# Triangular inverse moved onto a fixed two-bank PSUM tile, with its input gathered during the products step

A Trainium2 kernel in Tile, reviewed for correctness before it was run.

## The reference

~~~python
import jax, jax.numpy as jnp
from jax import lax
import numpy as np
D_MODEL = 1024
BATCH = 1
SEQ = 512
DEPTH = 2
GROUP_W = D_MODEL // 2
HEAD_DIM = 64
N_HEADS = GROUP_W // HEAD_DIM
D_MIX = 3 * GROUP_W
NORM_EPS = 1e-6
DECAY_LORA = 64
ICL_LORA = 64
RWKV_IN = 3 * GROUP_W + DECAY_LORA + ICL_LORA
GN_EPS = 64e-5
CONV_W = 4
LRU_C = 8.0
Q_LORA = D_MODEL // 4
KV_LORA = D_MODEL // 8
QK_NOPE = 64
QK_ROPE = 32
V_DIM = HEAD_DIM
ROPE_BASE = 10000.0
Q_BLOCK = 128
SPLITS = (RWKV_IN, GROUP_W, GROUP_W, GROUP_W, Q_LORA, KV_LORA, QK_ROPE, GROUP_W)
D_IN = RWKV_IN + GROUP_W + GROUP_W + GROUP_W + Q_LORA + KV_LORA + QK_ROPE + GROUP_W
kernel_name = "hybrid_rwkv7_rglru_mla_heads"
def _split_points(sizes):
    pts, acc = [], 0
    for s in sizes[:-1]:
        acc += s
        pts.append(acc)
    return pts
def rms_norm(x, g, eps=NORM_EPS):
    xf = x.astype(jnp.float32)
    y = xf * lax.rsqrt(jnp.mean(xf * xf, axis=-1, keepdims=True) + eps)
    return (y * g.astype(jnp.float32)).astype(x.dtype)
def token_shift(u):
    return jnp.pad(u[:, :-1], ((0, 0), (1, 0), (0, 0)))
def rwkv7_mix(u, mu, w0, w2, a0, a2, k_k, k_a, r_k, lnx_g, lnx_b):
    B, T, _ = u.shape
    u = u.astype(jnp.float32)
    u = u + mu * (token_shift(u) - u)
    r, k, v, wl, al = jnp.split(u, _split_points((GROUP_W, GROUP_W, GROUP_W, DECAY_LORA, ICL_LORA)), axis=-1)
    log_w = -jax.nn.softplus(-(w0 + jnp.tanh(wl) @ w2)) - 0.5
    decay = jnp.exp(-jnp.exp(log_w))
    a = jax.nn.sigmoid(a0 + al @ a2)
    heads = lambda t: t.reshape(B, T, N_HEADS, HEAD_DIM)
    kk = heads(k * k_k)
    kk = kk / jnp.maximum(jnp.sqrt(jnp.sum(kk * kk, axis=-1, keepdims=True)), 1e-12)
    k = k * (1.0 + (a - 1.0) * k_a)
    r_h, w_h, k_h, v_h, a_h = heads(r), heads(decay), heads(k), heads(v), heads(a)
    b_h = kk * a_h
    def step(S, inp):
        r_t, w_t, k_t, v_t, kk_t, b_t = inp
        sa = jnp.einsum('bhij,bhj->bhi', S, kk_t)
        S = S * w_t[:, :, None, :] - sa[..., None] * b_t[:, :, None, :] + v_t[..., None] * k_t[:, :, None, :]
        return S, jnp.einsum('bhij,bhj->bhi', S, r_t)
    xs = tuple(jnp.swapaxes(t, 0, 1) for t in (r_h, w_h, k_h, v_h, kk, b_h))
    S0 = jnp.zeros((B, N_HEADS, HEAD_DIM, HEAD_DIM), jnp.float32)
    _, y = lax.scan(step, S0, xs)
    y = jnp.swapaxes(y, 0, 1)
    mean = jnp.mean(y, axis=-1, keepdims=True)
    var = jnp.mean(jnp.square(y - mean), axis=-1, keepdims=True)
    y = ((y - mean) * lax.rsqrt(var + GN_EPS)).reshape(B, T, GROUP_W) * lnx_g + lnx_b
    bonus = jnp.sum(r_h * k_h * r_k, axis=-1, keepdims=True) * v_h
    return y + bonus.reshape(B, T, GROUP_W)
def rglru_mix(u, conv_w, conv_b, ga_w, ga_b, gx_w, gx_b, lam):
    B, T, _ = u.shape
    uf = u.astype(jnp.float32)
    up = jnp.pad(uf, ((0, 0), (CONV_W - 1, 0), (0, 0)))
    xc = conv_b + sum(up[:, j:j + T] * conv_w[j] for j in range(CONV_W))
    xb = xc.reshape(B, T, N_HEADS, HEAD_DIM)
    gate_r = jax.nn.sigmoid(jnp.einsum('bthi,hij->bthj', xb, ga_w).reshape(B, T, GROUP_W) + ga_b)
    gate_i = jax.nn.sigmoid(jnp.einsum('bthi,hij->bthj', xb, gx_w).reshape(B, T, GROUP_W) + gx_b)
    log_a = -LRU_C * gate_r * jax.nn.softplus(-lam)
    a = jnp.exp(log_a)
    bx = jnp.sqrt(-jnp.expm1(2.0 * log_a)) * (gate_i * xc)
    def combine(lhs, rhs):
        a_l, b_l = lhs
        a_r, b_r = rhs
        return a_l * a_r, a_r * b_l + b_r
    _, h = lax.associative_scan(combine, (a, bx), axis=1)
    return h
def apply_rope(x, cos, sin):
    half = x.shape[-1] // 2
    x1, x2 = x[..., :half], x[..., half:]
    return jnp.concatenate([x1 * cos - x2 * sin, x1 * sin + x2 * cos], axis=-1)
def mla_mix(q_lat, kv_lat, k_rope, q_norm_g, w_uq, kv_norm_g, w_ukv, cos, sin):
    B, T, _ = q_lat.shape
    q = (rms_norm(q_lat, q_norm_g) @ w_uq).reshape(B, T, N_HEADS, QK_NOPE + QK_ROPE)
    q_nope, q_rope = q[..., :QK_NOPE], q[..., QK_NOPE:]
    kv = (rms_norm(kv_lat, kv_norm_g) @ w_ukv).reshape(B, T, N_HEADS, QK_NOPE + V_DIM)
    k_nope, v = kv[..., :QK_NOPE], kv[..., QK_NOPE:]
    q_rope = apply_rope(q_rope, cos[:, None, :], sin[:, None, :])
    k_rope = apply_rope(k_rope, cos, sin)
    scale = (QK_NOPE + QK_ROPE) ** -0.5
    nb = T // Q_BLOCK
    qn_b = jnp.swapaxes(q_nope.reshape(B, nb, Q_BLOCK, N_HEADS, QK_NOPE), 0, 1)
    qr_b = jnp.swapaxes(q_rope.reshape(B, nb, Q_BLOCK, N_HEADS, QK_ROPE), 0, 1)
    k_pos = jnp.arange(T)
    def block(args):
        qn, qr, start = args
        s = jnp.einsum('bqhd,bkhd->bhqk', qn, k_nope) + jnp.einsum('bqhr,bkr->bhqk', qr, k_rope)
        s = s.astype(jnp.float32) * scale
        q_pos = start + jnp.arange(Q_BLOCK)
        s = jnp.where(k_pos[None, :] <= q_pos[:, None], s, -jnp.inf)
        p = jax.nn.softmax(s, axis=-1).astype(v.dtype)
        return jnp.einsum('bhqk,bkhd->bqhd', p, v)
    o = lax.map(block, (qn_b, qr_b, jnp.arange(nb) * Q_BLOCK))
    return jnp.swapaxes(o, 0, 1).reshape(B, T, GROUP_W)
def setup_inputs(seed: int = 0) -> dict:
    key = jax.random.key(seed)
    ks = jax.random.split(key, 32)
    f32 = jnp.float32
    nrm = lambda k, shape, fan_in: jax.random.normal(k, shape, f32) * (fan_in ** -0.5)
    gain = lambda k, shape: 1.0 + 0.02 * jax.random.normal(k, shape, f32)
    small = lambda k, shape: 0.01 * jax.random.normal(k, shape, f32)
    u_lam = jax.random.uniform(ks[21], (DEPTH, GROUP_W), f32, 0.9, 0.999)
    a_lam = u_lam ** (1.0 / LRU_C)
    return {
        'x': jax.random.normal(ks[0], (BATCH, SEQ, D_MODEL), f32),
        'ln_g': gain(ks[1], (DEPTH, D_MODEL)),
        'w_in': nrm(ks[2], (DEPTH, D_MODEL, D_IN), D_MODEL),
        'rwkv_mu': jax.random.uniform(ks[3], (DEPTH, RWKV_IN), f32),
        'rwkv_w0': jax.random.uniform(ks[4], (DEPTH, GROUP_W), f32, -6.0, 1.0),
        'rwkv_w2': nrm(ks[5], (DEPTH, DECAY_LORA, GROUP_W), DECAY_LORA),
        'rwkv_a0': 0.1 * jax.random.normal(ks[6], (DEPTH, GROUP_W), f32),
        'rwkv_a2': nrm(ks[7], (DEPTH, ICL_LORA, GROUP_W), ICL_LORA),
        'rwkv_k_k': 0.85 + 0.05 * jax.random.normal(ks[8], (DEPTH, GROUP_W), f32),
        'rwkv_k_a': 1.0 + 0.05 * jax.random.normal(ks[9], (DEPTH, GROUP_W), f32),
        'rwkv_r_k': 0.1 * jax.random.normal(ks[10], (DEPTH, N_HEADS, HEAD_DIM), f32),
        'rwkv_lnx_g': gain(ks[11], (DEPTH, GROUP_W)),
        'rwkv_lnx_b': small(ks[12], (DEPTH, GROUP_W)),
        'lru_conv_w': nrm(ks[13], (DEPTH, CONV_W, GROUP_W), CONV_W),
        'lru_conv_b': small(ks[14], (DEPTH, GROUP_W)),
        'lru_ga_w': nrm(ks[15], (DEPTH, N_HEADS, HEAD_DIM, HEAD_DIM), HEAD_DIM),
        'lru_ga_b': small(ks[16], (DEPTH, GROUP_W)),
        'lru_gx_w': nrm(ks[17], (DEPTH, N_HEADS, HEAD_DIM, HEAD_DIM), HEAD_DIM),
        'lru_gx_b': small(ks[18], (DEPTH, GROUP_W)),
        'lru_lam': jnp.log(a_lam) - jnp.log1p(-a_lam),
        'lru_out_g': gain(ks[19], (DEPTH, GROUP_W)),
        'mla_q_norm_g': gain(ks[20], (DEPTH, Q_LORA)),
        'mla_w_uq': nrm(ks[22], (DEPTH, Q_LORA, N_HEADS * (QK_NOPE + QK_ROPE)), Q_LORA),
        'mla_kv_norm_g': gain(ks[23], (DEPTH, KV_LORA)),
        'mla_w_ukv': nrm(ks[24], (DEPTH, KV_LORA, N_HEADS * (QK_NOPE + V_DIM)), KV_LORA),
        'mla_out_g': gain(ks[25], (DEPTH, GROUP_W)),
        'w_out': nrm(ks[26], (DEPTH, D_MIX, D_MODEL), D_MIX),
        'final_g': gain(ks[27], (D_MODEL,)),
    }
def reference(x, ln_g, w_in, rwkv_mu, rwkv_w0, rwkv_w2, rwkv_a0, rwkv_a2, rwkv_k_k, rwkv_k_a, rwkv_r_k,
              rwkv_lnx_g, rwkv_lnx_b, lru_conv_w, lru_conv_b, lru_ga_w, lru_ga_b, lru_gx_w, lru_gx_b, lru_lam,
              lru_out_g, mla_q_norm_g, mla_w_uq, mla_kv_norm_g, mla_w_ukv, mla_out_g, w_out, final_g):
    T = x.shape[1]
    half = QK_ROPE // 2
    inv_freq = ROPE_BASE ** (-jnp.arange(half, dtype=jnp.float32) * 2.0 / QK_ROPE)
    ang = jnp.arange(T, dtype=jnp.float32)[:, None] * inv_freq[None, :]
    cos, sin = jnp.cos(ang), jnp.sin(ang)
    pts = _split_points(SPLITS)
    h = x
    for l in range(DEPTH):
        xn = rms_norm(h, ln_g[l])
        proj = xn @ w_in[l]
        u_a, z_a, u_b, z_b, q_lat, kv_lat, k_rope, z_c = jnp.split(proj, pts, axis=-1)
        y_a = rwkv7_mix(u_a, rwkv_mu[l], rwkv_w0[l], rwkv_w2[l], rwkv_a0[l], rwkv_a2[l], rwkv_k_k[l],
                        rwkv_k_a[l], rwkv_r_k[l], rwkv_lnx_g[l], rwkv_lnx_b[l]).astype(h.dtype)
        y_b = rms_norm(rglru_mix(u_b, lru_conv_w[l], lru_conv_b[l], lru_ga_w[l], lru_ga_b[l], lru_gx_w[l],
                                 lru_gx_b[l], lru_lam[l]), lru_out_g[l]).astype(h.dtype)
        y_c = rms_norm(mla_mix(q_lat, kv_lat, k_rope, mla_q_norm_g[l], mla_w_uq[l], mla_kv_norm_g[l],
                               mla_w_ukv[l], cos, sin), mla_out_g[l]).astype(h.dtype)
        y = jnp.concatenate([y_a * jax.nn.silu(z_a), y_b * jax.nn.silu(z_b), y_c * jax.nn.silu(z_c)], axis=-1)
        h = h + y @ w_out[l]
    return rms_norm(h, final_g)
_drawn_inputs = setup_inputs
def setup_inputs(seed=0):
    import zlib
    import numpy as np
    out = dict(_drawn_inputs(seed))
    spreads = {}
    factors = {'rwkv_a0': 2.811,
     'rwkv_k_k': 3.285,
     'rwkv_lnx_g': 6.437,
     'rwkv_lnx_b': 8.0,
     'lru_ga_b': 8.0,
     'lru_gx_b': 8.0,
     'lru_out_g': 6.324,
     'mla_q_norm_g': 7.491,
     'mla_kv_norm_g': 4.392,
     'mla_out_g': 6.368,
     'final_g': 3.12}
    for name, (base, spread) in spreads.items():
        noise = np.random.default_rng([zlib.crc32(name.encode()), seed]).standard_normal(out[name].shape)
        drawn = base * np.exp(spread * noise) if base else spread * noise
        out[name] = __import__('jax').numpy.asarray(drawn.astype(out[name].dtype))
    for name, factor in factors.items():
        out[name] = (out[name] * factor).astype(out[name].dtype)
    return out
~~~

## The kernel before

This version passed the check below.

Parts that the change does not touch are left out, as marked.

~~~python
from contextlib import ExitStack
import concourse.bass as bass
import concourse.tile as tile
from concourse import mybir
from concourse._compat import with_exitstack
F32 = mybir.dt.float32
F32R = mybir.dt.float32r
BF16 = mybir.dt.bfloat16
I32 = mybir.dt.int32
AF = mybir.ActivationFunctionType
ALU = mybir.AluOpType
AX = mybir.AxisListType
PSUM = bass.MemoryType.PSUM
T = 512
D = 1024
DEPTH = 2
NH = 8
EPS = 1e-6
GN_EPS = 64e-5
LAT = 416
NEG = -1e30
EH = 0.6065306597126334
_VEC = [
# ... lines 24 to 26 left out
VO = {}
# ... lines 28 to 31 left out
NV = _o
_CST = [("ident", 128), ("amask", 128), ("cen", 128)]
CO = {}
# ... lines 35 to 38 left out
NCST = _o
@with_exitstack
def body(ctx, tc, x, wc, wl, wo, w2a2, gagx, wuq, wukv, vec, ln_g, fin_g, cst, out, depth=DEPTH):
    nc = tc.nc
    V, A, G = nc.vector, nc.scalar, nc.gpsimd
    P1 = ctx.enter_context(tc.tile_pool(name="p1", bufs=1))
    SB = ctx.enter_context(tc.tile_pool(name="sb", bufs=1))
    PS = ctx.enter_context(tc.tile_pool(name="ps", bufs=1, space=PSUM))
    DR = ctx.enter_context(tc.tile_pool(name="dr", bufs=1, space=bass.MemoryType.DRAM))
    cnt = [0]
    QS, QH = "sssssussussu", "sssus,ssssu,uuu,u sssus,ssssu,uuu,u sssus,ssssu,uuu,u u,uuu,uu,uuuuuuuu"
    BN = (2, 2, 0, 0)
    ORD1 = "M0 L0 L1 C0 M1 C1 P0 L2 O0 M2 U1 O1 C2 U2 P1 L3 M3 C3 U0 P2 O2"
    ORD2 = "G0 U3 G1 P3 G2 Z0 Z1 O3 G3 X0 f4 Z2 f0 f1 J0 f2 J1 K0 f3 V0 K1 V1 f5 V2 V3"
    ORD3 = "B0 H0 H1 H2 H3 A3 H4 H5 H6 H7 N0 A2 B1 g0 g1 R0 t0 t6 t1 t2 t4 Y0 t5 t3 t7 T0 g2 g3 T1"
    LO = "0ig12uw3yvcm"
    Q1 = "aoooottttaaaooookvvqvkqvkqkqqqqq"
    WA, WB, WC, WD = 4, 2, 2, 5
    def tl(tag, shape, dt=F32, bufs=1):
        cnt[0] += 1
        return SB.tile(list(shape), dt, tag=tag, name=f"{tag}_{cnt[0]}", bufs=bufs)
    def g2(shape=(128, 512)):
        return tl("g2", shape, F32, bufs=11)
    def c2(shape=(128, 512), dt=F32):
        return tl("c2", shape, dt, bufs=7)
    def c4(shape, dt=F32):
        return tl("c4", shape, dt, bufs=10)
    def c8(shape):
        return tl("c8", shape, F32, bufs=1)
    def am(shape):
        return tl("am", shape, F32, bufs=2)
    def sm(shape):
        return tl("sm", shape, F32, bufs=24)
    def ps(shape=(128, 512)):
        cnt[0] += 1
        return PS.tile(list(shape), F32, tag="ps", name=f"ps_{cnt[0]}", bufs=2)
    def ck(shape=(128, 512)):
        cnt[0] += 1
        return PS.tile(list(shape), F32, tag="ck", name=f"ck_{cnt[0]}", bufs=2)
    def acc(shape=(128, 512)):
        cnt[0] += 1
        return PS.tile(list(shape), F32, tag="acc", name=f"acc_{cnt[0]}", bufs=4)
    def spill():
        cnt[0] += 1
        return DR.tile([128, 512], F32, name=f"dr_{cnt[0]}")
    last = [None]
    cur = [None]
    SETS = {"S": "sigmoid_and_others", "E": "natural_log_exp_and_others", "Q": "sqrt_and_others"}
    NOSYNC = mybir.DependencyInfo(mybir.DependencyClass.NoSync, mybir.DependencyReason.DATA)
    def chained(ins):
        ins = getattr(ins, "ins", ins)
        if last[0] is not None:
            tc.add_manual_dep(ins, last[0].name, NOSYNC, reason="table order")
        last[0] = ins
    PE = nc.tensor
    def act(out, in_, func, **kw):
        st = {AF.Sigmoid: "S", AF.Tanh: "S", AF.Sqrt: "Q"}.get(func, "E")
        if cur[0] != st:
            chained(A.preload_act_table_set(SETS[st]))
            cur[0] = st
        chained(A.activation(out=out, in_=in_, func=func, **kw))
    def copy(out, in_, **kw):
        i = A.activation(out=out, in_=in_, func=AF.Copy, **kw)
        return getattr(i, "ins", i)
    C = P1.tile([128, NCST], F32, name="C")
    xv = x.rearrange("(n p) d -> p n d", p=128)
    hsrc = {(tt, n): xv[:, tt, n * 512:(n + 1) * 512] for tt in range(4) for n in range(2)}
    h, hss, hg, xn = {}, {}, {}, {}
    def norm_gains(g):
        gb = c4([128, D])
        nc.sync.dma_start(out=gb, in_=g.partition_broadcast(128))
        return gb
    def x_load(tt):
        h[tt] = c4([128, D])
        for n in range(2):
            nc.sync.dma_start(out=h[tt][:, n * 512:(n + 1) * 512], in_=hsrc[tt, n])
    vecs = P1.tile([128, DEPTH, NV], F32, name="vecs")
    cmk = g2([128, 2, 128])
    raws, gb0 = {}, c4([128, D])
    def raw_weights(j, hf):
        raws[j, hf] = tl("wr", [128, 512], F32, bufs=3)
        nc.sync.dma_start(out=raws[j, hf], in_=wc[0, j, :, 4 * hf:4 * hf + 4, :].rearrange("p k c -> p (k c)"))
    loads = {
        "i": lambda: nc.sync.dma_start(out=C[:, 0:128], in_=cst[:, 0:128]),
# ... lines 123 to 130 left out
    for t in LO:
        x_load(int(t)) if t.isdigit() else loads[t]()
    def cc(n):
        return C[:, CO[n][0]:CO[n][1]]
    ident, amask, cen = cc("ident"), cc("amask"), cc("cen")
    bones = P1.tile([128, 128], F32R, name="bones")
    cmask = P1.tile([128, 128], F32, name="cmask")
    ones2 = P1.tile([128, 2], F32, name="ones2")
    G.memset(ones2, 1.0)
    smask = P1.tile([128, 8, 64], F32, name="smask")
    G.memset(smask, 1.0)
    G.memset(smask[:, :, 0:1], 0.0)
    omu = P1.tile([128, DEPTH, 13], F32, name="omu")
    def rsqrt(ms, shape, tag=None):
        y, t = [tl(tag, shape, bufs=2) if tag else sm(shape) for _ in range(2)]
        V.tensor_scalar(out=y.bitcast(I32), in0=ms.bitcast(I32), scalar1=1, scalar2=None, op0=ALU.logical_shift_right)
        V.tensor_scalar(out=y.bitcast(I32), in0=y.bitcast(I32), scalar1=-1.0, scalar2=float(0x5F3759DF), op0=ALU.mult, op1=ALU.add)
# ... lines 148 to 154 left out
    def split(src, H, L, eng_l=None):
        copy(H, src)
        return (eng_l or V).tensor_tensor(out=L, in0=src, in1=f(H), op=ALU.subtract)
    behind, hc = [], {}
    wn = [0]
    wmod = [4]
    def weights(src, n=512, raw=None):
        if raw is None:
            raw = tl("wr", [128, n], F32, bufs=3)
            nc.sync.dma_start(out=raw, in_=src)
        H = tl("wH", [128, n], F32R, bufs=4)
        L = tl("wL", [128, n], F32R, bufs=4)
        wn[0] += 1
        i = copy(H, raw)
        if behind:
            tc.add_manual_dep(i, behind.pop(0).name, NOSYNC, reason="issue order")
        (V if wn[0] % wmod[0] == 0 else G).tensor_tensor(out=L, in0=raw, in1=f(H), op=ALU.subtract)
        return H, L
    def mm3(o, a, b, start, stop):
        PE.matmul(o, a[0], b[0], start=start, stop=False)
        PE.matmul(o, a[0], b[1], start=False, stop=False)
        PE.matmul(o, a[1], b[0], start=False, stop=stop)
    def h_half(tt, n):
        if n == 0:
# ... lines 179 to 181 left out
    def h_rstd(tt):
        ms = sm([128, 1])
        V.scalar_tensor_tensor(out=ms, in0=hss[tt][:, 0:1], scalar=EPS, in1=hss[tt][:, 1:2], op0=ALU.add, op1=ALU.add)
        return rsqrt_ln(ms, [128, 1])
    def rsqrt_ln(ms, shape):
        y, t = sm(shape), sm(shape)
        act(y, ms, AF.Ln)
        act(y, y, AF.Exp, scale=-0.5)
# ... lines 190 to 193 left out
    sp8 = P1.tile([128, DEPTH, 4], F32, name="sp8")
    nsp8 = P1.tile([128, DEPTH, 4], F32, name="nsp8")
# ... lines 196 to 218 left out
    def norm_tile(l, tt):
# ... lines 220 to 222 left out
        for j in range(2):
            p = ps([128, 4, 128])
            if l == 0:
                s = slice(512 * j, 512 * j + 512)
                src = g2()
                V.scalar_tensor_tensor(out=src, in0=h[tt][:, s], scalar=rs, in1=gb[:, s], op0=ALU.mult, op1=ALU.mult)
            else:
                src = hg[tt, j]
                V.tensor_scalar(out=src, in0=src, scalar1=rs, scalar2=None, op0=ALU.mult)
            for k in range(4):
                PE.transpose(p[:, k, :], src[:, k * 128:(k + 1) * 128], ident)
            xh = xH[:, 4 * j:4 * j + 4, c]
            hc[tt] = copy(xh, p)
            i = V.tensor_tensor(out=xL[:, 4 * j:4 * j + 4, c], in0=p, in1=f(xh), op=ALU.subtract)
        return i
    ov = out.rearrange("(n p) d -> p n d", p=128)
    def final_tile(tt):
        rs = h_rstd(tt)
        for n in range(2):
            y = hg[tt, n]
            if n:
                V.tensor_scalar(out=y, in0=y, scalar1=rs, scalar2=None, op0=ALU.mult)
            else:
                copy(y, y, scale=rs)
            (nc.sync, nc.scalar)[n].dma_start(out=ov[:, tt, n * 512:(n + 1) * 512], in_=y)
    def one_layer(l):
# ... lines 249 to 254 left out
        def proj(j, halves=False):
            if halves:
                o = acc()
                W = [weights(wc[l, j, :, 4 * hf:4 * hf + 4, :].rearrange("p k c -> p (k c)"), raw=raws.pop((j, hf), None)) for hf in range(2)]
# ... lines 259 to 269 left out
        def proj_parts(j):
            o = acc()
            def part(hf):
                H, L = weights(wc[l, j, :, 4 * hf:4 * hf + 4, :].rearrange("p k c -> p (k c)"))
                for k in range(4):
                    s = slice(k * 128, (k + 1) * 128)
                    kk = 4 * hf + k
                    mm3(o, (H[:, s], L[:, s]), xk(kk), kk == 0, kk == 7)
            return o, [lambda: part(0), lambda: part(1)]
        def gate_raw(j, o=None):
            o = o or proj(j)
            z = g2()
            copy(z, o)
            return z
        def silu(z):
# ... lines 285 to 290 left out
        def token_sums(sq):
            o = ck([128, 8])
            for tt in range(4):
                PE.matmul(o[:, 2 * tt:2 * tt + 2], sq[:, tt * 128:(tt + 1) * 128], ones2, start=True, stop=True)
            return o
        def mix_rstd(s, root=rsqrt):
# ... lines 297 to 299 left out
        def ysplit(y, eng=None):
            t = c4([128, 2, T], F32R)
            split(y, t[:, 0, :], t[:, 1, :], eng or V)
            return t
        def out_steps(m, y):
            W, os = {}, {}
            def step(n, tt, k):
                if tt == 0 and k == 0:
                    W[n] = [weights(wo[l, m, n, :, i, :]) for i in range(4)]
                if k == 0:
                    os[n, tt] = tl("hp", [128, 512], bufs=3), acc()
                    nc.sync.dma_start(out=os[n, tt][0], in_=hsrc[tt, n])
                hp, o = os[n, tt]
# ... lines 313 to 320 left out
        def out_parts(m, y, rs):
            os = {}
            def part(n, k):
                if k == 0:
                    for tt in range(4):
                        os[tt] = tl("hp", [128, 512], bufs=3), acc()
                        nc.sync.dma_start(out=os[tt][0], in_=hsrc[tt, n])
                W = weights(wo[l, m, n, :, k, :])
                for tt in range(4):
                    c = slice(tt * 128, (tt + 1) * 128)
                    mm3(os[tt][1], (y[k][:, 0, c], y[k][:, 1, c]), W, k == 0, k == 3)
                for tt in range(4) if k == 3 else ():
                    hp, o = os[tt]
                    V.scalar_tensor_tensor(out=hp, in0=o, scalar=rs[:, 2 * tt:2 * tt + 1], in1=hp, op0=ALU.mult, op1=ALU.add)
# ... lines 335 to 338 left out
        def out_proj(m, y, rs, final):
            if final:
                if l + 1 < depth:
                    norm_start(l + 1, norm_gains(ln_g[l + 1]))
                else:
                    xn[depth] = (None, None, norm_gains(fin_g))
            for n in range(2):
                hps, os = {}, {}
                def start(tt):
                    hps[tt] = tl("hp", [128, 512], bufs=3)
                    nc.sync.dma_start(out=hps[tt], in_=hsrc[tt, n])
                    os[tt] = acc()
# ... lines 351 to 353 left out
                def finish(tt):
                    o, hp = os[tt], hps[tt]
                    if final and n == 0:
                        h[tt] = c4([128, D])
                    hv = h[tt][:, n * 512:(n + 1) * 512] if final else hp
                    if rs is None:
                        V.tensor_tensor(out=hv, in0=o, in1=hp, op=ALU.add)
                    else:
                        V.scalar_tensor_tensor(out=hv, in0=o, scalar=rs[:, 2 * tt:2 * tt + 1], in1=hp, op0=ALU.mult, op1=ALU.add)
                    if not final or l + 1 < depth:
# ... lines 364 to 366 left out
                    if final:
                        h_half(tt, n)
                        norm_gain(l + 1, tt, n)
                        if n == 1:
                            norm_tile(l + 1, tt) if l + 1 < depth else final_tile(tt)
                if final and n == 1:
                    W = [weights(wo[l, m, n, :, k, :]) for k in range(4)]
# ... lines 374 to 378 left out
                else:
                    for tt in range(4):
                        start(tt)
                    for k in range(4):
                        W = weights(wo[l, m, n, :, k, :])
                        for tt in range(4):
                            mm(tt, k, W)
                        if k == 1 and callable(rs):
                            rs = rs()
                    for tt in range(4):
                        finish(tt)
        wmod[0] = WD
        def mixed(j, halves=False):
            o = proj(j, halves)
            pd = tl("hp", [128, T + 1], bufs=3)
            G.memset(pd[:, 0:1], 0.0)
            copy(pd[:, 1:T + 1], o, scale=vc("mu", j))
            m = g2()
            V.scalar_tensor_tensor(out=m, in0=o, scalar=omu[:, l, j:j + 1], in1=pd[:, 0:T], op0=ALU.mult, op1=ALU.add)
            return m
        w2, wa, wlo = c4([128, 2, T], F32R), c4([128, 2, T], F32R), c4([128, 2, T], F32R)
        lo, hi = slice(0, 64), slice(64, 128)
        for i, rr in enumerate((lo, hi)):
            wf = g2()
            nc.sync.dma_start(out=wf, in_=w2a2[l, i])
            copy(w2[:, i, :], wf)
            G.tensor_tensor(out=wlo[:, i, :], in0=wf, in1=f(w2[:, i, :]), op=ALU.subtract)
        m = mixed(12, True)
        act(m[lo], m[lo], AF.Tanh)
        for i, (rr, ro) in enumerate(((lo, hi), (hi, lo))):
            split(m[rr], wa[rr, i, :], wa[ro, i, :])
        AM = [am([128, 32, 128]) for _ in range(2)]
        UV = tl("UV", [128, 4, 8, 128])
        PC = tl("PC", [128, 4, 8], bufs=2)
        BT, AR, bonus = [], [], []
        def head_sums(s):
            H, L = c2(dt=F32R), c2(dt=F32R)
            split(s, H, L)
            o = ps()
            PE.matmul(o, bones, H, start=True, stop=False)
            PE.matmul(o, bones, L, start=False, stop=True)
            return o
        def ch8(ap):
            return ap.rearrange("p (c s) -> p c s", c=8)
        def ch42(ap, par):
            return ap.rearrange("p (c e s) -> p c e s", c=4, e=2)[:, :, par, :]
        sig, mix = {}, {}
        def low_rank(p):
            c = slice(p * 128, (p + 1) * 128)
            for i, (n, rr) in enumerate((("w0", lo), ("a0", hi))):
                o = ps()
                PE.matmul(o, w2[:, i, c], wa[:, i, :], start=True, stop=False)
                PE.matmul(o, wlo[:, i, c], wa[:, i, :], start=False, stop=True)
                s = g2()
                act(s, o, AF.Sigmoid, bias=vc(n, p))
# ... lines 434 to 436 left out
        def chain(p):
# ... lines 438 to 443 left out
            Q = cl
# ... lines 445 to 456 left out
            V.scalar_tensor_tensor(out=kk, in0=k, scalar=vc("k_k", p), in1=y, op0=ALU.mult, op1=ALU.mult)
            ar = c4([128, 2, T])
            V.scalar_tensor_tensor(out=ch8(ar[:, 0, :]), in0=ch8(kk), scalar=-256.0, in1=pw[:, :, 0:64], op0=ALU.mult, op1=ALU.mult)
            b = kk
            V.scalar_tensor_tensor(out=b, in0=kk, scalar=256.0, in1=a, op0=ALU.mult, op1=ALU.mult)
            V.tensor_scalar(out=a, in0=a, scalar1=1.0, scalar2=vc("k_a", p), op0=ALU.subtract, op1=ALU.mult)
            V.scalar_tensor_tensor(out=k, in0=a, scalar=1.0, in1=k, op0=ALU.add, op1=ALU.mult)
            G.tensor_tensor(out=ch8(ar[:, 1, :]), in0=ch8(r), in1=pw[:, :, 1:65], op=ALU.mult)
            copy(PC[:, p, :], pw[:, :, 64])
            bk = c4([128, 8, 2, 64])
            for par in range(2):
                G.tensor_tensor(out=bk[:, par::2, par, :], in0=ch42(b, par), in1=ch42(Q, par), op=ALU.mult)
                G.tensor_tensor(out=bk[:, par::2, 1 - par, :], in0=ch42(k, par), in1=ch42(Q, par), op=ALU.mult)
            AR.append(ar)
            mix[p] += (bk,)
        def bonus_term(p):
            r, k, v, _ = mix[p]
            bo = r
            V.scalar_tensor_tensor(out=bo, in0=r, scalar=vc("r_k", p), in1=k, op0=ALU.mult, op1=ALU.mult)
            o = head_sums(bo)
            V.tensor_tensor(out=bo, in0=o, in1=v, op=ALU.mult)
            A.activation(out=bo, in_=bo, func=AF.Identity, bias=vc("lnx_b", p))
            bd = spill()
            nc.sync.dma_start(out=bd, in_=bo)
            bonus.append(bd)
        def products(p):
            ar, bk = AR[p], mix[p][3]
            for par in range(2):
                os = ps([128, 4, 128]), ck([128, 4, 128])
                for cp in range(4):
                    for e in range(2):
                        rr = slice(e * 64, (e + 1) * 64)
                        ch = 2 * cp + par
                        PE.matmul(os[e][:, cp, :].rearrange("p (x s) -> p x s", x=2), bk[rr, ch, :, :].rearrange("p x s -> p (x s)"),
                                  ar[rr, :, ch * 64:(ch + 1) * 64], start=True, stop=True)
                for e in range(2):
                    V.tensor_tensor(out=AM[par][:, p * 8 + e * 4:p * 8 + e * 4 + 4, :], in0=os[e],
                                    in1=amask.unsqueeze(1).to_broadcast([128, 4, 128]), op=ALU.mult)
            bt = c4([128, 8, 128])
            for j in range(2):
                o = ps()
                for i in range(4):
                    PE.transpose(o[:, i * 128:(i + 1) * 128], bk[:, 4 * j + i, :, :].rearrange("p x s -> p (x s)"), ident)
                copy(bt[:, 4 * j:4 * j + 4, :].rearrange("p a b -> p (a b)"), o)
            BT.append(bt)
        def values(p):
            v = mix[p][2]
            o = ps([128, 4, 128])
            for cp in range(4):
                PE.matmul(o[64:128, cp, :], v[:, (2 * cp) * 64:(2 * cp + 1) * 64], cen, start=True, stop=True)
                PE.matmul(o[0:64, cp, :], v[:, (2 * cp + 1) * 64:(2 * cp + 2) * 64], cen, start=True, stop=True)
            copy(UV[64:128, p, 0::2, :], o[64:128])
            copy(UV[0:64, p, 1::2, :], o[0:64])
        gza = []
        steps = {"L": low_rank, "M": mixes, "C": chain, "O": bonus_term, "P": products, "U": values}
        def run(order):
            for s in order.split():
                steps[s[0]](int(s[1]))
        run(ORD1)
        if l == 0:
            decay_rates()
        wmod[0] = WA
        gza = []
        def gate_a(p):
            z = gate(13 + p)
            zd = spill()
            nc.sync.dma_start(out=zd, in_=z)
            gza.append(zd)
        steps["G"] = gate_a
        gz = []
        steps["Z"] = lambda j: gz.append(gate(21 + j))
        yb = []
        stb = {}
        gw = tl("w2", [128, 2, 4, 64])
        nc.sync.dma_start(out=gw, in_=gagx[l])
        st = {}
        def lru_a(*js, o=None):
            for j in js:
                o = o or proj(17 + j)
                ub = g2([128, T + 3])
                G.memset(ub[:, 0:3], 0.0)
                copy(ub[:, 3:], o)
                xc = g2()
                A.activation(out=xc, in_=o, func=AF.Identity, scale=vc("cw", 12 + j), bias=vc("cb", j))
                for t in range(3):
                    V.scalar_tensor_tensor(out=xc, in0=ub[:, t:t + T], scalar=vc("cw", 4 * t + j), in1=xc, op0=ALU.mult, op1=ALU.add)
                gt = []
                for w in range(2):
                    o = ps()
                    for e in range(2):
                        hr = slice(64 * e, 64 * e + 64)
                        PE.matmul(o[hr, :], gw[hr, w, j, :], xc[hr, :], start=True, stop=True)
                    s = g2()
                    act(s, o, AF.Sigmoid, bias=vc("gx_b" if w else "ga_b", j))
                    gt.append(s)
                G.tensor_tensor(out=gt[1], in0=gt[1], in1=xc, op=ALU.mult)
                th = g2()
                act(th, gt[0], AF.Tanh, scale=sp8[:, l, j:j + 1])
                st[j] = (gt[0], gt[1], th)
                o = None
        def lru_b(*js):
            for j in js:
                a, bx, th = st[j]
                act(a, a, AF.Exp, scale=nsp8[:, l, j:j + 1])
                a2 = g2()
                G.tensor_tensor(out=a2, in0=a, in1=a, op=ALU.mult)
                V.scalar_tensor_tensor(out=a2, in0=a2, scalar=1.0, in1=th, op0=ALU.add, op1=ALU.mult)
                V.tensor_scalar(out=a2, in0=a2, scalar1=1.0e-34, scalar2=None, op0=ALU.max)
                st[j] += (a2,)
            for j in js:
                a, bx, th, a2 = st[j]
                act(a2, a2, AF.Sqrt)
                G.tensor_tensor(out=bx, in0=bx, in1=a2, op=ALU.mult)
                hs = th
                V.tensor_tensor_scan(out=hs, data0=a, data1=bx, initial=0.0, op0=ALU.mult, op1=ALU.add)
                sq = a2
                if j == 0:
                    stb[0] = tl("sqn", [128, T])
                    A.activation(out=stb[0], in_=hs, func=AF.Square)
                else:
                    A.activation(out=sq, in_=hs, func=AF.Square)
                    G.tensor_tensor(out=stb[0], in0=stb[0], in1=sq, op=ALU.add)
                V.scalar_tensor_tensor(out=hs, in0=hs, scalar=vc("out_g", j), in1=gz[j], op0=ALU.mult, op1=ALU.mult)
                yb.append(hs)
        inv = {}
        def substitute():
            X = c4([128, 32, 32])
            for q in range(4):
                par, blk = q // 2, q % 2
                rows = slice(32 * q, 32 * q + 32)
                V.transpose(out=X[rows].rearrange("p t s -> p (t s)"), in_=AM[par][rows, :, blk * 32:(blk + 1) * 32].rearrange("p s t -> p t s"))
            tm = tl("xt", [128, 240])
            for k in range(1, 31):
                n = 31 - k
                tv = tm[:, 0:n * k].rearrange("p (t s) -> p t s", t=n)
                V.tensor_tensor(out=tv, in0=X[:, k + 1:32, k:k + 1].to_broadcast([128, n, k]),
                                in1=X[:, k:k + 1, 0:k].to_broadcast([128, n, k]), op=ALU.mult)
                V.tensor_tensor(out=X[:, k + 1:32, 0:k], in0=X[:, k + 1:32, 0:k], in1=tv, op=ALU.add)
            V.memset(X.rearrange("p t s -> p (t s)")[:, 0:1024:33], 1.0)
            X1 = inv["X1"] = c4([128, 32, 32])
            V.transpose(out=X1.rearrange("p s y -> p (s y)"), in_=X.rearrange("p t s -> p s t"))
            TT = inv["T"] = c8([128, 32, 64])
            for q in range(4):
                par, blk = q // 2, q % 2
                rows = slice(32 * q, 32 * q + 32)
                if blk == 1:
                    G.memset(TT[rows, :, 0:32], 0.0)
                V.transpose(out=TT[rows, :, blk * 32:(blk + 1) * 32].rearrange("p s t -> p t s"), in_=X[rows].rearrange("p t s -> p (t s)"))
        def corner_left(hf):
            go = ck([128, 16, 32])
            for i in range(16):
                for par in range(2):
                    r0 = slice(64 * par, 64 * par + 32)
                    r1 = slice(64 * par + 32, 64 * par + 64)
                    sy = 16 * hf + i
                    PE.matmul(go[r1, i, :], AM[par][r0, sy, 32:64], inv["X1"][r0, :, sy], start=True, stop=True)
            gs = inv[hf] = c2([128, 16, 32])
            for par in range(2):
                r1 = slice(64 * par + 32, 64 * par + 64)
                copy(gs[r1], go[r1])
        def corner_right(hf):
            xo, TT = ck([128, 16, 32]), inv["T"]
            for i in range(16):
                for par in range(2):
                    r0 = slice(64 * par, 64 * par + 32)
                    r1 = slice(64 * par + 32, 64 * par + 64)
                    PE.matmul(xo[r0, i, :], inv[hf][r1, i, :], TT[r1, 16 * hf + i, 32:64], start=True, stop=True)
            for par in range(2):
                r0 = slice(64 * par, 64 * par + 32)
                copy(TT[r0, 16 * hf:16 * hf + 16, 32:64], xo[r0])
        R0 = []
        def a_values(p):
            wmod[0] = WB
            if p == 0:
                R0.extend(c4([128, 4, 4, 64]) for _ in range(2))
            o = ck([128, 8, 64])
            for e in range(2):
                for cp in range(4):
                    for par in range(2):
                        kr_ = slice(64 * (1 - par), 64 * (1 - par) + 64)
                        ur = slice(64 * par, 64 * par + 64)
                        PE.matmul(o[ur, e * 4 + cp, :], AM[par][kr_, p * 8 + e * 4 + cp, 0:64], UV[kr_, p, 2 * cp + par, e * 64:(e + 1) * 64],
                                  start=True, stop=True)
            for e in range(2):
                copy(R0[e][:, p, :, :], o[:, 4 * e:4 * e + 4, :])
        PX = {}
        def fill(n):
            if n % 2 == 0:
                PX[n // 2] = proj_parts((24, 17, 18)[n // 2])
            PX[n // 2][1][n % 2]()
            if n == 1:
                gz.append(gate(24, PX[0][0]))
            elif n % 2:
                lru_a(n // 2 - 1, o=PX[n // 2][0])
        steps.update({"X": lambda _: substitute(), "J": corner_left, "K": corner_right, "V": a_values, "f": fill})
        yts = []
        vr = tl("vr", [128, 4, 4, 2])
        S = [None] * 8
        def chunk(ch):
            cp, par = ch // 2, ch % 2
            ur = slice(64 * par, 64 * par + 64)
            rt = None
            if ch:
                rt = c2([128, 2, 4, 64])
                uo = [ck([128, 4, 64]) for _ in range(2)]
                for p in range(4):
                    for e in range(2):
                        hr = slice(64 * e, 64 * e + 64)
                        PE.matmul(uo[e][ur, p, :], AR[p][hr, 0, ch * 64:(ch + 1) * 64], S[ch][hr, p, :], start=True, stop=True)
                for e in range(2):
                    V.tensor_tensor(out=rt[ur, e, :, :], in0=uo[e][ur, :, :], in1=R0[e][ur, :, cp, :], op=ALU.add)
            to = ck([128, 2, 4, 64])
            for e in range(2):
                for p in range(4):
                    r = rt[ur, e, p, :] if ch else R0[e][ur, p, cp, :]
                    PE.matmul(to[ur, e, p, :], inv["T"][ur, p * 8 + e * 4 + cp, :], r, start=True, stop=True)
            copy(UV[ur, :, ch, 0:64], to[ur, 0])
            V.tensor_copy(out=UV[ur, :, ch, 64:128], in_=to[ur, 1])
            if ch < 7:
                so = ck([128, 4, 64])
                for p in range(4):
                    for e in range(2):
                        hr = slice(64 * e, 64 * e + 64)
                        hc = slice(e * 64, (e + 1) * 64)
                        PE.matmul(so[hr, p, :], BT[p][:, ch, hc], UV[:, p, ch, hc], start=True, stop=True)
                sn = S[ch + 1] = tl("S", [128, 4, 64], bufs=3)
                pc = PC[:, :, ch:ch + 1].to_broadcast([128, 4, 64])
                if ch:
                    V.tensor_tensor(out=sn, in0=so, in1=S[ch], op=ALU.add)
                    V.tensor_tensor(out=sn, in0=sn, in1=pc, op=ALU.mult)
                else:
                    V.tensor_tensor(out=sn, in0=so, in1=pc, op=ALU.mult)
            if par == 0:
                return
            yt = c2([128, 4, 2, 64])
            sq = c2([128, 4, 2, 64])
            yo = [ck([128, 4, 64]) for _ in range(2)]
            for p in range(4):
                for e, q in ((0, 0), (1, 1), (0, 1), (1, 0)):
                    hr, uq, c = slice(64 * e, 64 * e + 64), slice(64 * q, 64 * q + 64), 2 * cp + q
                    if c:
                        PE.matmul(yo[e][uq, p, :], AR[p][hr, 1, c * 64:(c + 1) * 64], S[c][hr, p, :], start=p == 0, stop=False)
            for e in range(2):
                hc = slice(e * 64, (e + 1) * 64)
                for p in range(4):
                    for q in range(2):
                        uq, c = slice(64 * q, 64 * q + 64), 2 * cp + q
                        PE.matmul(yo[e][uq, p, :], AM[q][:, p * 8 + e * 4 + cp, 64:128], UV[:, p, c, hc], start=c == 0 and p == 0, stop=p == 3)
            for e in range(2):
                V.tensor_copy(out=yt[:, :, e, :], in_=yo[e])
# ... lines 707 to 709 left out
        def group_norm():
            V.tensor_scalar(out=vr, in0=vr, scalar1=1.0 / 64.0, scalar2=GN_EPS, op0=ALU.mult, op1=ALU.add)
            rs = rsqrt(vr, [128, 4, 4, 2], "vr2")
            for cp in range(4):
                V.tensor_tensor(out=yts[cp], in0=yts[cp], in1=rs[:, cp].unsqueeze(3).to_broadcast([128, 4, 2, 64]), op=ALU.mult)
        lat, ln_t, gzc = {}, {}, []
        misc = {}
        def lat_products(kk):
# ... lines 718 to 722 left out
            W = weights(wl[l, :, kk, :], LAT)
# ... lines 724 to 726 left out
        def latents(part):
            if part == 0:
                for tt in range(4):
                    ln_t[tt] = g2([128, 448])
                    copy(ln_t[tt][:, 0:LAT], lat[tt])
                return
            kcos, ksin = misc["k"][:, 0], misc["k"][:, 1]
# ... lines 734 to 742 left out
            for tt in range(4):
                q = ln_t[tt]
                V.tensor_scalar(out=q[:, 0:256], in0=q[:, 0:256], scalar1=rl[:, tt, 0:1], scalar2=None, op0=ALU.mult)
                V.tensor_scalar(out=q[:, 256:384], in0=q[:, 256:384], scalar1=rl[:, tt, 1:2], scalar2=None, op0=ALU.mult)
                a, b = tl("ro", [128, 32], bufs=4), tl("ro", [128, 32], bufs=4)
                V.tensor_tensor(out=a, in0=q[:, 384:416], in1=kcos[:, tt, :], op=ALU.mult)
                for d in range(2):
# ... lines 750 to 760 left out
        rsb = misc["rsb"]
        qtab = c4([128, 2, T])
        nc.sync.dma_start(out=qtab, in_=cst[:, NCST:NCST + 1024].rearrange("p (e t) -> p e t", e=2))
        latT = {}
        def lat_step(s):
            p = ps()
            if s == 3:
                for tt in range(4):
                    PE.transpose(p[0:64, tt * 128:(tt + 1) * 128], ln_t[tt][:, 384:448], ident)
                latT[3] = p
                return
            for tt in range(4):
                PE.transpose(p[:, tt * 128:(tt + 1) * 128], ln_t[tt][:, s * 128:(s + 1) * 128], ident)
            H, L = (lambda t: (t[:, 0, :], t[:, 1, :]))(c4([128, 2, T], F32R))
            gv = vc("qn_g", s) if s < 2 else vc("kvn_g", 0)
            copy(H, p, scale=gv)
            V.scalar_tensor_tensor(out=L, in0=p, scalar=gv, in1=f(H), op0=ALU.mult, op1=ALU.subtract)
            latT[s] = H, L
        ya = []
        def ya_step(p):
# ... lines 781 to 785 left out
            for cp in range(4):
                PE.transpose(o[:, cp * 128:(cp + 1) * 128], yts[cp][:, p, :, :].rearrange("p a b -> p (a b)"), ident)
            V.scalar_tensor_tensor(out=zz, in0=o, scalar=vc("lnx_g", p), in1=zz, op0=ALU.mult, op1=ALU.mult)
            V.tensor_tensor(out=zz, in0=zz, in1=bo, op=ALU.add)
            ya.append(ysplit(zz))
        op1 = out_parts(1, yb, rsb)
        WW = {}
        seqs = {"t": [lambda s=s: lat_step(s) for s in range(4)], "a": [lambda p=p: ya_step(p) for p in range(4)], "o": op1}
        K2 = am([128, 4, 2, T])
        def key_step(p):
# ... lines 796 to 799 left out
            s = slice(p * 128, (p + 1) * 128)
            mm3(o, (WK[0][:, s], WK[1][:, s]), latT[2], True, True)
            copy(K2[0:64, p, 0, :], o[0:64, :])
            copy(K2[64:128, p, 1, :], o[64:128, :])
            if p == 0:
                copy(K2[64:128, 0, 0, :], kr[0:64, :])
                copy(K2[0:64, 0, 1, :], kr[0:64, :])
            else:
                V.tensor_copy(out=K2[64:128, p, 0, :], in_=K2[64:128, 0, 0, :])
                V.tensor_copy(out=K2[0:64, p, 1, :], in_=K2[0:64, 0, 1, :])
        uvt = tl("UV", [128, 2, 2048])
        Vt = uvt[:, 0, :].rearrange("p (t h i) -> p t h i", t=4, h=8)
        PT = uvt[:, 1, :].rearrange("p (k t) -> p k t", k=4)
        def value_step(tt):
            if tt == 0:
                WW["v"] = weights(wukv[l, :, 512:1024])
            WV = WW["v"]
            c = slice(tt * 128, (tt + 1) * 128)
            o = ps()
            mm3(o, (latT[2][0][:, c], latT[2][1][:, c]), WV, True, True)
            copy(Vt[:, tt, :, :].rearrange("p h i -> p (h i)"), o)
        qT = am([128, 8, T])
        def query_step(h):
# ... lines 823 to 825 left out
            WQ = WW["q"]
# ... lines 827 to 838 left out
        def score_steps(p):
            if p % 2:
                big = c8([128, 4, T])
                pb = [c2()] + [big[:, i, :] for i in range(4)]
            else:
                pb = [c2() for _ in range(5)]
            P = {}
# ... lines 846 to 942 left out
def _layout(i):
# ... lines 944 to 946 left out
    L = DEPTH
# ... lines 948 to 979 left out
_ORDER = ["x", "wc", "wl", "wo", "w2a2", "gagx", "wuq", "wukv", "vec", "ln_g", "fin_g", "cst"]
def kernel(**inputs):
# ... lines 982 to 989 left out
    for name in _ORDER:
        a = lay[name]
        arrays[f"in_{name}_dram"] = a
        args.append(nc.dram_tensor(f"in_{name}_dram", a.shape, _mybir.dt.from_np(a.dtype), kind="ExternalInput").ap())
    args.append(nc.dram_tensor("out_0_dram", (T, D), F32, kind="ExternalOutput").ap())
# ... lines 995 to 999 left out
~~~

## The change

The forward substitution should run with its working matrix in PSUM instead of SBUF, so the two `ck` PSUM slots become one permanent two-bank tile that `ck()` hands out in alternation and `substitute()` borrows whole. The strided gather of the `AM` blocks moves to ScalarE copies into a tile `D`, issued during `products`, so that one 128-partition transpose replaces four. A compact tile `TD` receives the transposed inverse, feeds `corner_right` directly and is copied into `TT`.

~~~diff
--- before.py
+++ after.py
@@ -71,11 +71,21 @@
         return tl("sm", shape, F32, bufs=24)
     def ps(shape=(128, 512)):
         cnt[0] += 1
         return PS.tile(list(shape), F32, tag="ps", name=f"ps_{cnt[0]}", bufs=2)
+    cks = PS.tile([128, 2, 512], F32, tag="ck", name="ck", bufs=1)
+    ckn = [0]
     def ck(shape=(128, 512)):
-        cnt[0] += 1
-        return PS.tile(list(shape), F32, tag="ck", name=f"ck_{cnt[0]}", bufs=2)
+        ckn[0] += 1
+        n = 1
+        for s in shape[1:]:
+            n *= s
+        o = cks[:, ckn[0] % 2, 0:n]
+        if len(shape) == 3:
+            return o.rearrange("p (a b) -> p a b", a=shape[1])
+        if len(shape) == 4:
+            return o.rearrange("p (a b c) -> p a b c", a=shape[1], b=shape[2])
+        return o
     def acc(shape=(128, 512)):
         cnt[0] += 1
         return PS.tile(list(shape), F32, tag="acc", name=f"acc_{cnt[0]}", bufs=4)
     def spill():
@@ -491,8 +501,15 @@
                                   ar[rr, :, ch * 64:(ch + 1) * 64], start=True, stop=True)
                 for e in range(2):
                     V.tensor_tensor(out=AM[par][:, p * 8 + e * 4:p * 8 + e * 4 + 4, :], in0=os[e],
                                     in1=amask.unsqueeze(1).to_broadcast([128, 4, 128]), op=ALU.mult)
+                if p == 1 and par == 0:
+                    inv["D"] = c4([128, 32, 32])
+                for d in () if p == 0 else (0, 1) if p == 1 else (p,):
+                    for blk in range(2):
+                        q = 2 * par + blk
+                        rows = slice(32 * q, 32 * q + 32)
+                        copy(inv["D"][rows, :, 8 * d:8 * d + 8].rearrange("p t s -> p s t"), AM[par][rows, 8 * d:8 * d + 8, blk * 32:(blk + 1) * 32])
             bt = c4([128, 8, 128])
             for j in range(2):
                 o = ps()
                 for i in range(4):
@@ -507,8 +524,9 @@
                 PE.matmul(o[0:64, cp, :], v[:, (2 * cp + 1) * 64:(2 * cp + 2) * 64], cen, start=True, stop=True)
             copy(UV[64:128, p, 0::2, :], o[64:128])
             copy(UV[0:64, p, 1::2, :], o[0:64])
         gza = []
+        inv = {}
         steps = {"L": low_rank, "M": mixes, "C": chain, "O": bonus_term, "P": products, "U": values}
         def run(order):
             for s in order.split():
                 steps[s[0]](int(s[1]))
@@ -577,32 +595,31 @@
                     A.activation(out=sq, in_=hs, func=AF.Square)
                     G.tensor_tensor(out=stb[0], in0=stb[0], in1=sq, op=ALU.add)
                 V.scalar_tensor_tensor(out=hs, in0=hs, scalar=vc("out_g", j), in1=gz[j], op0=ALU.mult, op1=ALU.mult)
                 yb.append(hs)
-        inv = {}
         def substitute():
-            X = c4([128, 32, 32])
-            for q in range(4):
-                par, blk = q // 2, q % 2
-                rows = slice(32 * q, 32 * q + 32)
-                V.transpose(out=X[rows].rearrange("p t s -> p (t s)"), in_=AM[par][rows, :, blk * 32:(blk + 1) * 32].rearrange("p s t -> p t s"))
+            X, X0 = cks.rearrange("p a (t s) -> p (a t) s", s=32), c4([128, 32, 32])
+            TT = inv["T"] = c8([128, 32, 64])
+            for q in (1, 3):
+                G.memset(TT[32 * q:32 * q + 32, :, 0:32], 0.0)
+            V.transpose(out=X0.rearrange("p t s -> p (t s)"), in_=inv["D"].rearrange("p t s -> p (t s)"))
+            V.tensor_copy(out=X, in_=X0)
             tm = tl("xt", [128, 240])
             for k in range(1, 31):
                 n = 31 - k
                 tv = tm[:, 0:n * k].rearrange("p (t s) -> p t s", t=n)
-                V.tensor_tensor(out=tv, in0=X[:, k + 1:32, k:k + 1].to_broadcast([128, n, k]),
+                V.tensor_tensor(out=tv, in0=X0[:, k + 1:32, k:k + 1].to_broadcast([128, n, k]),
                                 in1=X[:, k:k + 1, 0:k].to_broadcast([128, n, k]), op=ALU.mult)
                 V.tensor_tensor(out=X[:, k + 1:32, 0:k], in0=X[:, k + 1:32, 0:k], in1=tv, op=ALU.add)
             V.memset(X.rearrange("p t s -> p (t s)")[:, 0:1024:33], 1.0)
             X1 = inv["X1"] = c4([128, 32, 32])
             V.transpose(out=X1.rearrange("p s y -> p (s y)"), in_=X.rearrange("p t s -> p s t"))
-            TT = inv["T"] = c8([128, 32, 64])
+            TD = inv["TD"] = c4([128, 32, 32])
+            V.transpose(out=TD.rearrange("p s t -> p t s"), in_=X.rearrange("p t s -> p (t s)"))
             for q in range(4):
-                par, blk = q // 2, q % 2
                 rows = slice(32 * q, 32 * q + 32)
-                if blk == 1:
-                    G.memset(TT[rows, :, 0:32], 0.0)
-                V.transpose(out=TT[rows, :, blk * 32:(blk + 1) * 32].rearrange("p s t -> p t s"), in_=X[rows].rearrange("p t s -> p (t s)"))
+                blk = q % 2
+                V.tensor_copy(out=TT[rows, :, blk * 32:(blk + 1) * 32], in_=TD[rows])
         def corner_left(hf):
             go = ck([128, 16, 32])
             for i in range(16):
                 for par in range(2):
@@ -619,9 +636,9 @@
             for i in range(16):
                 for par in range(2):
                     r0 = slice(64 * par, 64 * par + 32)
                     r1 = slice(64 * par + 32, 64 * par + 64)
-                    PE.matmul(xo[r0, i, :], inv[hf][r1, i, :], TT[r1, 16 * hf + i, 32:64], start=True, stop=True)
+                    PE.matmul(xo[r0, i, :], inv[hf][r1, i, :], inv["TD"][r1, 16 * hf + i, :], start=True, stop=True)
             for par in range(2):
                 r0 = slice(64 * par, 64 * par + 32)
                 copy(TT[r0, 16 * hf:16 * hf + 16, 32:64], xo[r0])
         R0 = []
~~~

## The check

The check is the build for the chip, then a run in the instruction-level simulator with its race detector on. The run must end, and the outputs must be finite and agree with the reference within bounds. The ways it can end:

A. it passes
B. a data race: two accesses to the same memory (SBUF, PSUM or DRAM) that nothing orders, a PSUM bank conflict among them
C. a semaphore race: a wait that different increments can meet, or an increment or clear that is not ordered with a wait and can change what the wait sees
D. deadlock or hang: instructions wait on each other for ever, whether the build finds the cycle, the simulator stops, or the run times out
E. NaN or inf turns up in an output or on the way
F. wrong values: finite, but they differ from the reference by more than the check allows
G. a read of memory that was never written or still holds another tile's data, or an access out of bounds
H. the build refuses the kernel: no space, an operand or instruction that the hardware rules do not allow, or a check of the builder such as low-precision accumulation
I. the chip stops the program with an error

## The review, before the run

**`ck()` as a fixed alternation.** Slot release no longer protects these tiles. Order now comes from the access history on `cks`, kept per bank. This is sound only if the result two calls back has had its last read, in program order, before a call writes.
- `products` makes one call per `par`, and V reads it at once.
- In `chunk`, both `uo` are read by the `rt` adds before `to` is written. `to` is copied out before `so`, and `so` is read before `yo`.
- With `ch == 7` there is no `so`, and the two `yo` still land on different banks.
- `corner_left`, `corner_right`, `a_values` and `token_sums` each take one bank and read it promptly.

A long-lived result alongside several short ones would break the alternation where a free pool would not. No visible caller does that; the elided score code cannot be checked.

**PSUM size and bits.** `ps` 2 + `cks` 2 + `acc` 4 = 8 banks. Each matmul output `cks[:, b, 0:n]` stays in one bank. The `yo` groups rely on `start=p == 0` clearing their own bank and quadrants, as before.

**Substitution in PSUM.** The Trainium skill's PSUM page allows VectorE only one PSUM tensor input. The product reads `X0` (SBUF) and `X` (PSUM); the update reads `X` and `tv` (SBUF). Column k of rows above k is changed only at steps later than k, so `X0[:, k + 1:32, k:k + 1]` equals the current value. `V.tensor_copy(out=X, in_=X0)` fills all 1024 words, so nothing unwritten is read. All PSUM writes are fp32. The view `"p a (t s) -> p (a t) s"` merges because 16·32 = 512. `V.transpose` from a PSUM source is new; no rule shown forbids it.

**Layout of `D`.** `D[y, t, sys] = AM[par][y, sys, 32*blk + t]`. The block transpose gives `X0[32q+sys, t, y]`, the same as the old four transposes. Coverage is d = 0,1 at p = 1, then 2 and 3, for both `par` and both `blk`: all 32 systems on all 128 rows. P0 precedes P1, and P3 precedes step `X0`. `inv = {}` now precedes `run(ORD1)`.

**`TD` and `TT`.** On odd q, `TT[..., 32:64]` equals `TD`, so the new `corner_right` operand is the same data. The zero blocks are still q = 1 and 3.

**`c4` slots (10).** This place deserves the least trust.
- Before P1, nine are live: `w2`, `wa`, `wlo`, `ar0`–`ar2`, `bk1`, `bk2`, `bt0`. `D` makes ten, so `bt1` must wait for `bk1`. Its last readers are the j = 1 transposes, which need only the second `ps` slot, freed by V's read of `par` 1. They do not wait for `bt1`.
- L3 then frees three. C3 starts from seven live tiles, as C2 did.
- At P3: four `ar`, three `bt`, `bk3` and `D` make nine; `bt3` makes ten.
- In `substitute`: eight + `D` + `X0` = ten. `D` goes before `X1`, and `X0` goes before `TD`.
- At V0: eight + `X1` + `TD` = ten. J1 frees `X1` for `R0[0]`. `R0[1]` must wait for `TD`, last read in K1, which the code places after V0. The `ck` calls J0, J1, K0, V0, K1 take banks a, b, a, b, a. K1 therefore waits for K0's copies, not for V0's blocked copy, and needs no new `c4` tile. Its copies are not in the `chained` table order. K1 can be scheduled first, so there is no cycle.

**Other buffers.** `TT` has the single `c8` slot, shared in turn with `big`; the earlier `G.memset` only moves its first write. Reuse of a bank by K0 after J0 touches different quadrants, but same-bank pairs are serialised.

**Numerics.** The arithmetic and its order are unchanged in fp32; the added moves are plain copies.

Chances: A 71%, B 4%, C 1%, D 9%, E 1%, F 6%, G 2%, H 5%, I 1%.

Forecast: A

## The result

The version deadlocked.

~~~text
DeadlockException: Deadlock detected!
Tile hp_550_3079 (needed by I-3081, InstDMACopy from kernel.py::337) is waiting for a slot of tag 'hp' of pool 'sb' (bufs=3); all of that tag's slots are held by hp_544_3070, hp_546_3073, hp_548_3076.
Tile c4_376_1917 (needed by I-1935, InstActivation from kernel.py::111) is waiting for a slot of tag 'c4' of pool 'sb' (bufs=10); all of that tag's slots are held by c4_109_513, c4_145_674, c4_149_708, c4_199_917, c4_205_971, c4_246_1145, c4_251_1194, c4_287_1378, c4_336_1645, c4_375_1916.
Tile g2_510_2940 (needed by I-2941, InstActivation from kernel.py::109) is waiting for a slot of tag 'g2' of pool 'sb' (bufs=11); all of that tag's slots are held by g2_374_1914, g2_386_2025, g2_414_2330, g2_441_2601, g2_451_2664, g2_460_2707, g2_498_2893, g2_499_2895, g2_500_2897, g2_501_2899, g2_509_2938.
Tile wH_596_3254 (needed by I-3256, InstActivation from kernel.py::111) is waiting for a slot of tag 'wH' of pool 'sb' (bufs=4); all of that tag's slots are held by wH_553_3084, wH_556_3102, wH_559_3120, wH_562_3138.
Tile wr_604_3306 (needed by I-3307, InstDMACopy from kernel.py::174) is waiting for a slot of tag 'wr' of pool 'sb' (bufs=3); all of that tag's slots are held by wr_595_3252, wr_598_3270, wr_601_3288.
If the tiles on a line above must be live at the same time, raise bufs= for their tag or give some of them another tag.
  line 1012, in kernel: with _tile.TileContext(nc) as tc:
~~~

## The repair

A later version passed the same check. Against the failing version:

~~~diff
--- before.py
+++ after.py
@@ -496,21 +496,21 @@
                 for cp in range(4):
                     for e in range(2):
                         rr = slice(e * 64, (e + 1) * 64)
                         ch = 2 * cp + par
                         PE.matmul(os[e][:, cp, :].rearrange("p (x s) -> p x s", x=2), bk[rr, ch, :, :].rearrange("p x s -> p (x s)"),
                                   ar[rr, :, ch * 64:(ch + 1) * 64], start=True, stop=True)
                 for e in range(2):
                     V.tensor_tensor(out=AM[par][:, p * 8 + e * 4:p * 8 + e * 4 + 4, :], in0=os[e],
                                     in1=amask.unsqueeze(1).to_broadcast([128, 4, 128]), op=ALU.mult)
-                if p == 1 and par == 0:
-                    inv["D"] = c4([128, 32, 32])
-                for d in () if p == 0 else (0, 1) if p == 1 else (p,):
+                if p == 0 and par == 0:
+                    inv["D"] = c8([128, 2, 32, 32])[:, 0]
+                for d in (p,):
                     for blk in range(2):
                         q = 2 * par + blk
                         rows = slice(32 * q, 32 * q + 32)
                         copy(inv["D"][rows, :, 8 * d:8 * d + 8].rearrange("p t s -> p s t"), AM[par][rows, 8 * d:8 * d + 8, blk * 32:(blk + 1) * 32])
             bt = c4([128, 8, 128])
             for j in range(2):
                 o = ps()
                 for i in range(4):
                     PE.transpose(o[:, i * 128:(i + 1) * 128], bk[:, 4 * j + i, :, :].rearrange("p x s -> p (x s)"), ident)
@@ -592,23 +592,23 @@
                     stb[0] = tl("sqn", [128, T])
                     A.activation(out=stb[0], in_=hs, func=AF.Square)
                 else:
                     A.activation(out=sq, in_=hs, func=AF.Square)
                     G.tensor_tensor(out=stb[0], in0=stb[0], in1=sq, op=ALU.add)
                 V.scalar_tensor_tensor(out=hs, in0=hs, scalar=vc("out_g", j), in1=gz[j], op0=ALU.mult, op1=ALU.mult)
                 yb.append(hs)
         def substitute():
             X, X0 = cks.rearrange("p a (t s) -> p (a t) s", s=32), c4([128, 32, 32])
+            V.transpose(out=X0.rearrange("p t s -> p (t s)"), in_=inv["D"].rearrange("p t s -> p (t s)"))
+            V.tensor_copy(out=X, in_=X0)
             TT = inv["T"] = c8([128, 32, 64])
             for q in (1, 3):
                 G.memset(TT[32 * q:32 * q + 32, :, 0:32], 0.0)
-            V.transpose(out=X0.rearrange("p t s -> p (t s)"), in_=inv["D"].rearrange("p t s -> p (t s)"))
-            V.tensor_copy(out=X, in_=X0)
             tm = tl("xt", [128, 240])
             for k in range(1, 31):
                 n = 31 - k
                 tv = tm[:, 0:n * k].rearrange("p (t s) -> p t s", t=n)
                 V.tensor_tensor(out=tv, in0=X0[:, k + 1:32, k:k + 1].to_broadcast([128, n, k]),
                                 in1=X[:, k:k + 1, 0:k].to_broadcast([128, n, k]), op=ALU.mult)
                 V.tensor_tensor(out=X[:, k + 1:32, 0:k], in0=X[:, k + 1:32, 0:k], in1=tv, op=ALU.add)
             V.memset(X.rearrange("p t s -> p (t s)")[:, 0:1024:33], 1.0)
             X1 = inv["X1"] = c4([128, 32, 32])
@@ -631,19 +631,19 @@
             for par in range(2):
                 r1 = slice(64 * par + 32, 64 * par + 64)
                 copy(gs[r1], go[r1])
         def corner_right(hf):
             xo, TT = ck([128, 16, 32]), inv["T"]
             for i in range(16):
                 for par in range(2):
                     r0 = slice(64 * par, 64 * par + 32)
                     r1 = slice(64 * par + 32, 64 * par + 64)
-                    PE.matmul(xo[r0, i, :], inv[hf][r1, i, :], inv["TD"][r1, 16 * hf + i, :], start=True, stop=True)
+                    PE.matmul(xo[r0, i, :], inv[hf][r1, i, :], TT[r1, 16 * hf + i, 32:64], start=True, stop=True)
             for par in range(2):
                 r0 = slice(64 * par, 64 * par + 32)
                 copy(TT[r0, 16 * hf:16 * hf + 16, 32:64], xo[r0])
         R0 = []
         def a_values(p):
             wmod[0] = WB
             if p == 0:
                 R0.extend(c4([128, 4, 4, 64]) for _ in range(2))
             o = ck([128, 8, 64])
~~~

## Which parts matter

Each of these was run through the same check:

- only the part of the repair at lines 505 to 507 (from `if p == 1 and par == 0:`) of the failing version: deadlocked, as before
- only the part of the repair at lines 601 to 601 (from `TT = inv["T"] = c8([128, 32, 64])`) of the failing version: deadlocked, as before
- only the part of the repair at lines 604 to 605 (from `V.transpose(out=X0.rearrange("p t s -> p (t s)"), in_=inv["D"].rearran`) of the failing version: was refused by the build ("  line 1010, in kernel: with _tile.TileContext(nc) as tc:")
- only the part of the repair at lines 640 to 640 (from `PE.matmul(xo[r0, i, :], inv[hf][r1, i, :], inv["TD"][r1, 16 * hf + i, `) of the failing version: passed the check

## Why

The fault is a `c4` tile held open past the point where the tag needs its last slot. In code order:

1. Step `X0` runs `substitute()`, which creates `TD = inv["TD"] = c4([128, 32, 32])`.
2. `corner_right` reads it: `PE.matmul(xo[r0, i, :], inv[hf][r1, i, :], inv["TD"][r1, 16 * hf + i, :], ...)`. In `ORD2` the order is `J1 K0 f3 V0 K1`, so the last reads of `TD` are in K1.
3. V0, before K1, asks for two more tiles: `R0.extend(c4([128, 4, 4, 64]) for _ in range(2))`.

The message fits this count. `c4_375_1916` and `c4_376_1917` are consecutive, as `R0[0]` and `R0[1]` are. V0 then issues 2·4·2 = 16 matmuls, numbers 1918 to 1933, and two copies, 1934 and 1935. I-1935 is therefore `copy(R0[1][:, p, :, :], ...)`.

Among the ten holders, the last is `R0[0]`. Eight match the four `ar` and four `bt` tiles, all read later by `chunk`. The remaining one, `c4_336_1645`, is `TD`: the `X1` slot could go to `R0[0]` because its last read is J1, before V0.

So the waiter, V0's second copy, stands earlier in the code than K1, whose reads must finish before the holder lets go. This is a deadlock only if K1 cannot overtake that copy. Evidently it did not.

The likely tie is `cks`. V0's copies read it and K1's matmuls write it, and it is now a single tile rather than separate `ck` tiles. The two calls are consecutive, so they use different banks. A same-bank rule alone would not hold K1 back. That the builder ordered the two anyway is an inference; no run isolates the edge.

The other waiters, at I-2941 and later, stand well after I-1935 in the code. They look like later work that ran ahead and filled its own tags, though the message does not prove that for each.

The repair at line 640 decides. Alone it passed: `corner_right` reads `TT[r1, 16 * hf + i, 32:64]` again, so the last readers of `TD` are the copies into `TT` inside `substitute()`, before V0. At V0 the count is then 8 + 2 = 10. On those rows (odd `q`) the columns 32:64 of `TT` are copied from `TD`, so the operand is the same. This is a cure, not a silencing.

No other part passed alone; the other three together, without line 640, were not run. Putting `D` in `c8` from P0 (lines 505 to 507) deadlocked alone, and so did the part at line 601. The part at lines 604 to 605 alone, which takes away the statements that fill `X0` and `X`, was refused by the build. Together, these parts move `D` out of `c4` and create `TT` after the reads of `D` in the one-slot `c8` tag.

Putting K1 before V0 in `ORD2`, or giving `TD` a tag of its own if SBUF has room, should also break the wait; not run.

## On a chip

No program came out, because the deadlock was found when the kernel was built, so nothing reaches a chip in this form. The Trainium skill's PSUM page says accesses to different banks run clean, so if the inferred `cks` ordering is the tie, it is the builder's and not a hardware limit.

## The review in hindsight

The review chose the right place and lost it at the last step. It named `c4` as the place that "deserves the least trust", counted the tag full at V0, and wrote: "`R0[1]` must wait for `TD`, last read in K1, which the code places after V0." That is the wait in the tool's message.

It then dismissed it: "K1 therefore waits for K0's copies, not for V0's blocked copy, and needs no new `c4` tile", and "K1 can be scheduled first, so there is no cycle." The bank sequence was right. What was assumed without checking is that different banks of one tile give no ordering, and that K1 would in fact be scheduled ahead of the blocked copy.

The code gave reason for doubt before any run. `ck()` now returns views of the one tile `cks`, so V0's read and K1's write are accesses to the same tile, where the earlier version had separate tiles. Nothing in the code makes K1 come first, while `ORD2` puts V0 first. A count that closes only through reordering should have moved far more than 9% to D.

## What to carry to other kernels

When a change adds a tile to a full tag, or makes an existing tile be read later, write down its last reader in code order and compare that with the next first writes in the tag. If a slot is freed only by a reader placed after the tile that needs it, treat it as a possible deadlock and look for what lets or forces the reader to run first; here, changing that one read was enough to pass. Be doubly careful when separate PSUM tiles are merged into views of one tile: disjoint banks did not save this kernel, though whether the merge supplied the blocking edge was not isolated.
